# Transformer layers, adaptive-norm attention and pooling, then a 64-expert mixture-of-experts

A Trainium2 kernel in Tile, and a series of changes to it. Each change is traced through the code, then its result is given.

The kernel runs dense transformer layers on a 256 by 1024 residual `x`, kept in two-slot tag `x` of pool `xp`, and ends with a routed mixture of 64 experts. TensorE multiplies into PSUM, ScalarE and VectorE evacuate, many operands are split into a high and a low part, and Tile inserts the waits and assigns slots from each tag's first writes and releases. In the expert phase, `wp` holds the weights of `NB` experts, `select` and `gather` make the one-hot tiles and gathered tokens of four experts at a time, and the loop over `NP` pairs runs `stage_b` for pair `n` and `stage_a` for pair `n + 1`. Each expert takes up to 64 tokens on this path, and `overflow(n, nv)` handles the rest in nested `tc.If` blocks for counts above 64, 128 and 192. All results accumulate in the four PSUM tiles `acc`, which the final loop combines with `x`.

## The inputs

The reference program's inputs, by name, type and shape:

~~~text
x: float32 [1, 256, 1024]
ln_gain: float32 [2, 2, 1024]
ln_bias: float32 [2, 2, 1024]
mlp_w_up: float32 [2, 1024, 4096]
mlp_w_down: float32 [2, 4096, 1024]
w_in_even: float32 [1, 1024, 2840]
w_out_even: float32 [1, 1024, 1024]
diff_lambda: float32 [1, 4, 64]
diff_subln: float32 [1, 128]
nsa_pe: float32 [1, 2, 32, 64]
nsa_cmp_w1: float32 [1, 2, 2048, 256]
nsa_cmp_b1: float32 [1, 2, 256]
nsa_cmp_w2: float32 [1, 2, 256, 64]
w_in_odd: float32 [1, 1024, 3088]
fox_f_bias: float32 [1, 16]
w_out_odd: float32 [1, 1024, 1024]
c_2: float32 [1, 1024]
ctx_2: float32 [1, 256, 1024]
c_ctx_2: float32 [1024]
w_ada_2: float32 [1, 1024, 6144]
b_ada_2: float32 [1, 6144]
norm1_g_2: float32 [1, 1024]
norm2_g_2: float32 [1, 1024]
w_in_2: float32 [1, 1024, 1280]
attn_sink_2: float32 [1, 8]
pool_w_2: float32 [1, 4, 128, 128]
pool_scale_2: float32 [1, 512]
w_out_2: float32 [1, 1024, 1024]
w_router_2: float32 [1, 1024, 64]
router_bias_2: float32 [1, 64]
w_gate_2: float32 [1, 64, 1024, 256]
w_up_2: float32 [1, 64, 1024, 256]
w_down_2: float32 [1, 64, 256, 1024]
ws_gate_2: float32 [1, 1024, 256]
ws_up_2: float32 [1, 1024, 256]
ws_down_2: float32 [1, 256, 1024]
final_g_2: float32 [1024]
~~~

## The kernel

This version passes the check below. Parts that the changes do not touch are left out, as marked.

~~~python
import math
from contextlib import ExitStack
import numpy as np
import concourse.bass as bass
import concourse.tile as tile
from concourse import mybir
from concourse._compat import with_exitstack
F32 = mybir.dt.float32
F32R = mybir.dt.float32r
BF16 = mybir.dt.bfloat16
I32 = mybir.dt.int32
AF = mybir.ActivationFunctionType
ALU = mybir.AluOpType
AX = mybir.AxisListType
P = 128
S = 256
D = 1024
ALPHA = 4.0 ** 0.25
NEG = -1e30
NE = 64
def constants():
    c = {}
# ... lines 23 to 33 left out
    col = np.tile(np.arange(64), 4).astype(np.float32)
# ... lines 35 to 47 left out
    U = (np.arange(S)[:, None] <= np.arange(S)[None]).astype(np.float32)
# ... lines 49 to 63 left out
def tile_net(ctx: ExitStack, tc: tile.TileContext, a, out, dbg=None):
# ... lines 65 to 67 left out
    def dump(name, ap):
        if dbg and name in dbg:
            sy.dma_start(dbg[name], ap)
    def bc(ap, *shape):
        return ap.to_broadcast(list(shape))
    cp = ctx.enter_context(tc.tile_pool(name="cp", bufs=1))
    PSUM = bass.MemoryType.PSUM
    pmm = ctx.enter_context(tc.tile_pool(name="pmm", bufs=2, space=PSUM))
    ptp = ctx.enter_context(tc.tile_pool(name="ptp", bufs=2, space=PSUM))
    sm = ctx.enter_context(tc.tile_pool(name="sm", bufs=4))
    xp = ctx.enter_context(tc.tile_pool(name="xp", bufs=2))
    cur = {}
    def ps(tag):
        pool = {"mm": pmm, "tp": ptp}.get(tag) or cur[tag]
        return pool.tile([P, 512], F32, tag=tag, name="ps_" + tag)
    class psum_phase:
        def __init__(self, **tags):
            self.tags = tags
        def __enter__(self):
            self.es = ExitStack()
            cur.clear()
            for t, n in self.tags.items():
                cur[t] = self.es.enter_context(tc.tile_pool(name="p" + t, bufs=n, space=PSUM))
        def __exit__(self, *e):
            self.es.close()
    ident = cp.tile([P, P], F32, name="ident")
# ... lines 94 to 96 left out
    identb = cp.tile([P, P], BF16, name="identb")
    ve.tensor_copy(identb, ident)
    eps5 = cp.tile([P, 2], F32, name="eps5")
    ve.memset(eps5[:, 0:1], 1e-5)
    ve.memset(eps5[:, 1:2], 1e-6)
    x = xp.tile([P, 2, D], F32, tag="x", name="x0")
    for tb in range(2):
        sy.dma_start(x[:, tb], x_in[tb * P:(tb + 1) * P, :])
    def const(name, shape, src=None):
        t = cp.tile(shape, F32, name="c_" + name)
        sy.dma_start(t, a[name] if src is None else src)
        return t
    rope = const("rope", [P, 2, 32])
# ... lines 110 to 113 left out
    maskb = cp.tile([P, 2, P], BF16, name="maskb")
    ve.tensor_copy(maskb, masks)
    dense = ctx.enter_context(ExitStack())
    xtp = dense.enter_context(tc.tile_pool(name="xtp", bufs=1))
    raw = dense.enter_context(tc.tile_pool(name="raw", bufs=4))
    hlp = dense.enter_context(tc.tile_pool(name="hlp", bufs=3))
    def load(src, k, n):
        t = raw.tile([P, k, n], F32, tag="raw", name="raw")
        sy.dma_start(t, src)
        return t
    def split(v, k, n):
        h = hlp.tile([P, k, n], F32R, tag="wh", name="wh")
        l = hlp.tile([P, k, n], F32R, tag="wl", name="wl")
        se.activation(h, v, AF.Copy)
        ve.tensor_tensor(l, v, h.bitcast(F32), op=ALU.subtract)
        return h, l
    def mm3(o, xh, xl, wh, wl, start, stop):
        te.matmul(o, xh, wh, start=start, stop=False, skip_group_check=True)
        te.matmul(o, xl, wh, start=False, stop=False, skip_group_check=True)
        te.matmul(o, xh, wl, start=False, stop=stop, skip_group_check=True)
# ... lines 134 to 146 left out
    def split_T(xx, xh, xl):
        for tb in range(2):
            for q in range(2):
                b = ps("tp")
                for j in range(4):
                    te.transpose(b[:, j * P:(j + 1) * P], xx[:, tb, (4 * q + j) * P:(4 * q + j + 1) * P], ident)
                hv = xh[:, 4 * q:4 * q + 4, tb * P:(tb + 1) * P]
                bv = b.rearrange("p (j t) -> p j t", j=4)
                se.activation(hv, bv, AF.Copy)
                ve.tensor_tensor(xl[:, 4 * q:4 * q + 4, tb * P:(tb + 1) * P], bv, hv.bitcast(F32), op=ALU.subtract)
    def xT_tiles():
        xh = xtp.tile([P, 8, S], F32R, tag="xh", name="xh")
        xl = xtp.tile([P, 8, S], F32R, tag="xl", name="xl")
        return xh, xl
    lns = ctx.enter_context(ExitStack())
    lnp = lns.enter_context(tc.tile_pool(name="lnp", bufs=1))
    def load_ln(layer, i):
        g = lnp.tile([P, D], F32, tag="lng", name="lng")
        b = lnp.tile([P, D], F32, tag="lnb", name="lnb")
        sy.dma_start(g, bc(a["ln_gain"][layer, i:i + 1, :], P, D))
        sy.dma_start(b, bc(a["ln_bias"][layer, i:i + 1, :], P, D))
        return g, b
    def ln(acc, xx, gb):
        g, b = gb
        y = xp.tile([P, 2, D], F32, tag="x", name="xn")
        for tb in range(2):
            st = sm.tile([P, 2, 6], F32, tag="st", name="st")
            for hf in range(2):
                s = slice(hf * 512, hf * 512 + 512)
                ve.scalar_tensor_tensor(y[:, tb, s], xx[:, tb, s], ALPHA, acc[tb][hf], op0=ALU.mult, op1=ALU.add)
                ve.bn_stats(st[:, hf], y[:, tb, s])
            mv = sm.tile([P, 4], F32, tag="mv", name="mv")
            ve.bn_aggr(mv[:, 0:2], st)
            se.activation(mv[:, 2:3], mv[:, 1:2], AF.Sqrt, bias=eps5[:, 0:1])
            ve.reciprocal(mv[:, 3:4], mv[:, 2:3])
# ... lines 182 to 185 left out
    def mlp(xh, xl, wup, wdn, mp):
        acc = [[ps("acc") for _ in range(2)] for _ in range(2)]
        def up(c):
            bk = [ps("mm"), ps("mm")]
            for r in range(2):
                t = load(wup[r * 512:(r + 1) * 512, c * 512:(c + 1) * 512].rearrange("(k p) f -> p k f", p=P), 4, 512)
                for hf in range(2):
                    wh, wl = split(t[:, 2 * hf:2 * hf + 2, :], 2, 512)
                    for k in range(2):
                        kt = 4 * r + 2 * hf + k
                        for fb in range(4):
                            o = bk[fb // 2][:, (fb % 2) * S:(fb % 2) * S + S]
                            f = slice(fb * P, fb * P + P)
                            st = kt == 0 and fb % 2 == 0
                            te.matmul(o, wh[:, k, f], xh[:, kt, :], start=st, stop=False, skip_group_check=True)
                            te.matmul(o, wh[:, k, f], xl[:, kt, :], start=False, stop=False, skip_group_check=True)
                            te.matmul(o, wl[:, k, f], xh[:, kt, :], start=False, stop=kt == 7, skip_group_check=True)
            hh = mp.tile([P, 4, S], F32R, tag="hh", name="hh")
            hl = mp.tile([P, 4, S], F32R, tag="hl", name="hl")
            for i in range(2):
                rr = mp.tile([P, 512], F32, tag="rr", name="rr")
                sq = mp.tile([P, 512], F32, tag="sq", name="sq")
# ... lines 208 to 213 left out
        def down(c, hh, hl):
            for r in range(2):
                r0 = c * 512 + r * 256
                t = load(wdn[r0:r0 + 256, :].rearrange("(k p) f -> p k f", p=P), 2, D)
                for k in range(2):
                    fb = 2 * r + k
                    wh, wl = split(t[:, k, :].rearrange("p (a b) -> p a b", a=2), 2, 512)
                    for tb in range(2):
                        s = slice(tb * P, tb * P + P)
                        for hf in range(2):
                            mm3(acc[tb][hf], hh[:, fb, s], hl[:, fb, s], wh[:, hf, :], wl[:, hf, :],
                                c == 0 and fb == 0, c == 7 and fb == 3)
# ... lines 226 to 233 left out
    def out_part(mh, ml, w, hf, r, pt, first, last):
        t = load(w[r * 512:(r + 1) * 512, hf * 512:(hf + 1) * 512].rearrange("(k p) f -> p k f", p=P), 4, 512)
        for h2 in range(2):
            wh, wl = split(t[:, 2 * h2:2 * h2 + 2, :], 2, 512)
            for k in range(2):
                kt = 4 * r + 2 * h2 + k
                for tb in range(2):
                    s = slice(tb * P, tb * P + P)
                    mm3(pt[tb], mh[:, kt, s], ml[:, kt, s], wh[:, k, :], wl[:, k, :],
                        first and h2 == 0 and k == 0, last and h2 == 1 and k == 1)
    def rope16(v, H, tb, ap):
        t = ap.tile([P, 8, 16], F32, tag="ropet", name="ropet")
        r = rope[:, tb]
        ge.tensor_tensor(t[:, :H, 0:8], v[:, :, 8:16], bc(r[:, None, 16:24], P, H, 8), op=ALU.mult)
        ge.tensor_tensor(t[:, :H, 8:16], v[:, :, 0:8], bc(r[:, None, 24:32], P, H, 8), op=ALU.mult)
        ge.tensor_tensor(v[:, :, 0:16], v[:, :, 0:16], bc(r[:, None, 0:16], P, H, 16), op=ALU.mult)
        ge.tensor_tensor(v[:, :, 0:16], v[:, :, 0:16], t[:, :H, :], op=ALU.add)
    def to_T(dst, src, n, tb, eng):
        b = ps("tp")
        for j in range(n):
            te.transpose(b[:, j * P:(j + 1) * P], src[:, j * P:(j + 1) * P], ident)
        bv = b[:, :n * P].rearrange("p (j t) -> p j t", j=n)
        o = dst[:, :, tb * P:(tb + 1) * P]
        if eng is se:
            se.copy(o, bv)
        else:
            ve.tensor_copy(o, bv)
    def scores(q, k0, k1, ap, extra=None):
        pt = ap.tile([P, 2, 384], F32, tag="pt", name="pt")
        l = sm.tile([P, 2, 2], F32, tag="l", name="l")
        m = sm.tile([P, 2, 4], F32, tag="m", name="m")
# ... lines 265 to 281 left out
    def p_T(pv, ap, eng):
        b = ps("tp")
        for j in range(3):
            te.transpose(b[:, j * P:(j + 1) * P], pv[:, j * P:(j + 1) * P], ident)
        t = ap.tile([P, 384], F32, tag="pT", name="pT")
        if eng is se:
            se.copy(t, b[:, :384])
        else:
            ve.tensor_copy(t, b[:, :384])
        return t
    def hl_evac(b, mh, ml):
        se.activation(mh, b, AF.Copy)
        ve.tensor_tensor(ml, b, mh.bitcast(F32), op=ALU.subtract)
    def pv_pair(b, pts, v, start):
        for tb in range(2):
            for h in range(2):
                o = b[h * 64:h * 64 + 64, tb * P:S]
                te.matmul(o, v(h, tb), pts[h][:, tb * S:tb * S + S - tb * P], start=start and tb == 0, stop=False,
                          skip_group_check=True)
    xh, xl = xT_tiles()
    split_T(x, xh, xl)
    W = a["w_in_even"][0]
    def mix_tiles(mixp):
        return (mixp.tile([P, 8, S], F32R, tag="mh", name="mh"), mixp.tile([P, 8, S], F32R, tag="ml", name="ml"))
    with ExitStack() as es:
        mh, ml = mix_tiles(es.enter_context(tc.tile_pool(name="mix0", bufs=1)))
        ap = es.enter_context(tc.tile_pool(name="at0", bufs=2))
        a1 = es.enter_context(tc.tile_pool(name="at0s", bufs=1))
        gb = load_ln(0, 0)
        pe_sb = a1.tile([32, P], F32, name="pe_sb")
        sy.dma_start(pe_sb, a["nsa_pe"][0].rearrange("j (a b) d -> (j a) (b d)", b=2))
        b1_sb = a1.tile([64, 256], F32, name="b1_sb")
        for j in range(2):
            sy.dma_start(b1_sb[32 * j:32 * j + 32, :], bc(a["nsa_cmp_b1"][0, j:j + 1, :], 32, 256))
        w2_sb = a1.tile([P, 2, 2, 64], F32, name="w2_sb")
        sy.dma_start(w2_sb, a["nsa_cmp_w2"][0].rearrange("j (k p) d -> p j k d", p=P))
        lp = a1.tile([P, 256], F32, name="lp")
        sy.dma_start(lp, bc(a["diff_lambda"][0:1].rearrange("o a b -> o (a b)"), P, 256))
        g08 = a1.tile([P, P], F32, name="g08")
        sy.dma_start(g08, bc(a["diff_subln"][0:1, :], P, P))
        ve.tensor_scalar(g08, g08, 0.8, None, op0=ALU.mult)
        lt = sm.tile([P, 2, 64], F32, tag="lt", name="lt", bufs=1)
        lpv = lp.rearrange("p (a b c) -> p a b c", a=2, b=2)
        ve.tensor_mul(lt, lpv[:, :, 0, :], lpv[:, :, 1, :])
        ls = sm.tile([P, 4], F32, tag="ls", name="ls", bufs=1)
# ... lines 327 to 330 left out
        peT = a1.tile([P, 2, 16], F32, name="peT")
# ... lines 332 to 340 left out
        for br in ("s", "w"):
            kT[br] = a1.tile([P, 2, S], F32, name="kT" + br)
            v_sb[br] = a1.tile([P, 2, P], F32, name="v" + br)
        def kv_branch(br, psrc, tb):
            kd = ap.tile([P, 2, 2, 64], F32, tag="kd", name="kd")
            ve.tensor_copy(kd, bc(psrc[:, 0:128].rearrange("p (g d) -> p g d", g=2)[:, :, None, :], P, 2, 2, 64))
            rope16(kd.rearrange("p g e d -> p (g e) d"), 4, tb, ap)
            se.copy(v_sb[br][:, tb, :], psrc[:, 128:256])
            to_T(kT[br], kd.rearrange("p g e d -> p (g e d)"), 2, tb, ve)
        CT = [a1.tile([P, 16, 2, 16], F32, name=f"CT{j}") for j in range(2)]
        ptc = [ps("s") for _ in range(2)]
        for tb in range(2):
            h = ap.tile([P, 4, 2, 64], F32, tag="hc", name="hc")
# ... lines 354 to 370 left out
        gate = a1.tile([P, 2, 24], F32, name="gate")
# ... lines 372 to 377 left out
        def qk_chunk(c0, scale, name):
            pt = proj(xh, xl, W, c0, 512)
            T = a1.tile([P, 4, S], F32, name=name)
            for tb in range(2):
                h = ap.tile([P, 8, 64], F32, tag="hq", name="hq")
                se.activation(h.rearrange("p h d -> p (h d)"), pt[tb], AF.Copy, scale=scale)
                rope16(h, 8, tb, ap)
                to_T(T, h.rearrange("p h d -> p (h d)"), 4, tb, ve)
            return T
# ... lines 387 to 394 left out
        hid = a1.tile([64, 256], F32, name="hid")
# ... lines 396 to 400 left out
        hidT = a1.tile([P, 2, 32], F32, name="hidT")
        hidR = a1.tile([P, 2, 2, 4, 16], F32, name="hidR")
# ... lines 403 to 413 left out
        vblk = a1.tile([P, 8, 64], F32, name="vblk")
        ve.tensor_tensor(vblk, bc(b2[:, None, 0:64], P, 8, 64), bc(blk[:, :, None], P, 8, 64), op=ALU.mult)
        kcs = a1.tile([32, 2, 64], F32, name="kcs")
        ve.tensor_copy(kcs, bc(b[:32, None, 0:64], 32, 2, 64))
        kct = a1.tile([32, 2, 16], F32, name="kct")
# ... lines 419 to 424 left out
        kcT = a1.tile([P, 32], F32, name="kcT")
        ve.tensor_copy(kcT, b[:, 0:32])
        pcT = a1.tile([P, S], F32, name="pcT")
        for tb in range(2):
# ... lines 429 to 433 left out
            sc = ap.tile([P, 8, 16], F32, tag="scm", name="scm")
            r = sm.tile([P, 2, 8], F32, tag="scr", name="scr")
# ... lines 436 to 448 left out
        def nsa_pair(p):
# ... lines 450 to 453 left out
            for bi, br in ((1, "s"), (2, "w")):
                pt, l = scores(qnT[:, p], kT[br][:, g], kT[br][:, g], ap)
                f = sm.tile([P, 2, 2], F32, tag="f", name="f")
# ... lines 457 to 459 left out
                for h in range(2):
                    ve.tensor_scalar(pt[:, h, 0:P], pt[:, h, 0:P], f[:, 0, h:h + 1], None, op0=ALU.mult)
                    ve.tensor_scalar(pt[:, h, P:384], pt[:, h, P:384], f[:, 1, h:h + 1], None, op0=ALU.mult)
                    pts.append(p_T(pt[:, h], ap, se if h else ve))
                pv_pair(o, pts, lambda h, tb: v_sb[br][:, tb, g * 64:(g + 1) * 64], False)
            hl_evac(o[:, :S], mh[:, 4 + p, :], ml[:, 4 + p, :])
        def diff_head(h, ob, va):
            pt, l = scores(qaT[:, h], kaT[:, h], kaT[:, h], ap)
            f = sm.tile([P, 2, 2], F32, tag="f", name="f")
# ... lines 469 to 483 left out
        va = a1.tile([P, 2, 512], F32, name="va")
# ... lines 485 to 495 left out
        for qb in range(2):
            sq = ap.tile([P, 512], F32, tag="osq", name="osq")
            se.activation(sq, ob[qb], AF.Square)
            r = sm.tile([P, 4], F32, tag="orr", name="orr")
# ... lines 500 to 502 left out
            on = ap.tile([P, 512], F32, tag="on", name="on")
# ... lines 504 to 512 left out
        if dbg and "mix0" in dbg:
            mt = a1.tile([P, 8, S], F32, name="mt")
            ve.tensor_add(mt, mh.bitcast(F32), ml.bitcast(F32))
            dump("mix0", mt)
        with psum_phase(acc=2):
            out_part(mh, ml, wo, 0, 0, acc0, False, True)
            acc1 = [ps("acc"), ps("acc")]
# ... lines 520 to 525 left out
    def mlp_layer(layer, x):
        gb = load_ln(layer, 1)
        xh, xl = xT_tiles()
        split_T(x, xh, xl)
        with tc.tile_pool(name="mp", bufs=2) as mp, psum_phase(acc=4):
            acc = mlp(xh, xl, a["mlp_w_up"][layer], a["mlp_w_down"][layer], mp)
            return ln(acc, x, gb)
    x = mlp_layer(0, x)
# ... lines 534 to 536 left out
    mo1 = ctx.enter_context(tc.tile_pool(name="mo1", bufs=1, side="right"))
    xgh = mo1.tile([P, 2, 8, P], F32R, name="xgh")
    xgl = mo1.tile([P, 2, 8, P], F32R, name="xgl")
    Rr = mo1.tile([P, 2, S], F32R, name="Rr")
    posm = mo1.tile([P, 2, NE], F32, name="posm")
    cnt = mo1.tile([1, 32], I32, name="cnt")
    iota = mo1.tile([P, 5, NE], F32, name="iota")
    ge.iota(iota, pattern=[[NE, 5], [1, NE]], base=0, channel_multiplier=0, allow_small_or_imprecise_dtypes=True)
    Gm = mo1.tile([P, D], F32, name="Gm")
    bps = ctx.enter_context(ExitStack())
    bp = bps.enter_context(tc.tile_pool(name="bp", bufs=1, side="right"))
    identr = bp.tile([P, P], F32R, name="identr")
    ve.tensor_copy(identr, ident)
    kTa = bp.tile([P, 2, 512], F32, name="kTa")
    vall = bp.tile([P, 4, P], F32, name="vall")
    nsink = bp.tile([P, 8], F32, name="nsink")
    sy.dma_start(nsink, bc(a["attn_sink_2"][0:1, :], P, 8))
    ve.tensor_scalar(nsink, nsink, -1.0, None, op0=ALU.mult)
    modrow = [bp.tile([P, 512], F32, name=f"mod{g}") for g in range(3)]
    sT = bp.tile([P, 8, 32], F32, name="sT")
    cs = bp.tile([16, 3, P], F32, name="cs")
# ... lines 558 to 567 left out
    def ada(g, wp):
        bt = wp.tile([P, 512], F32, tag="adab", name="adab")
# ... lines 570 to 574 left out
        for kt in range(8):
            t = wp.tile([P, 2048], F32, tag="adaw", name="adaw", bufs=2)
# ... lines 577 to 596 left out
    def mod_affine(isc, ish, src, gname, wp):
        A = wp.tile([P, D], F32, tag=f"A{src}", name="A")
        B = wp.tile([P, D], F32, tag=f"B{src}", name="B")
        sy.dma_start(A, bc(a[gname][0:1, :], P, D))
        for i, b in enumerate(mod_bcast(isc, src)):
            s = slice(i * 512, (i + 1) * 512)
            ve.scalar_tensor_tensor(A[:, s], b, 1.0, A[:, s], op0=ALU.add, op1=ALU.mult)
        for i, b in enumerate(mod_bcast(ish, src)):
            se.copy(B[:, i * 512:(i + 1) * 512], b)
        return A, B
    def rms_mod(xx, A, B, hx, wp):
        for tb in range(2):
            scr = wp.tile([P, D], F32, tag="rscr", name="rscr")
            r = sm.tile([P, 2], F32, tag="rms", name="rms")
            se.activation(scr, xx[:, tb], AF.Square, accum_out=r[:, 0:1])
            se.activation(r[:, 0:1], r[:, 0:1], AF.Sqrt, bias=eps5[:, 1:2], scale=1.0 / D)
            ve.reciprocal(r[:, 1:2], r[:, 0:1])
            ve.scalar_tensor_tensor(hx[:, tb], xx[:, tb], r[:, 1:2], A, op0=ALU.mult, op1=ALU.mult)
            ve.tensor_add(hx[:, tb], hx[:, tb], B)
    Wi = a["w_in_2"][0]
    def kv2(pt, slot, rope_fn, wp):
        for tb in range(2):
            kd = wp.tile([P, 2, 2, 64], F32, tag="kd", name="kd")
            ve.tensor_copy(kd, bc(pt[tb][:, 0:128].rearrange("p (g d) -> p g d", g=2)[:, :, None, :], P, 2, 2, 64))
            if rope_fn:
                rope_fn(kd.rearrange("p g e d -> p (g e) d"), 4, tb)
            se.copy(vall[:, 2 * slot + tb, :], pt[tb][:, 128:256])
            to_T(kTa[:, :, slot * S:(slot + 1) * S], kd.rearrange("p g e d -> p (g e d)"), 2, tb, ve)
    with tc.tile_pool(name="cx", bufs=1) as wp, psum_phase(acc=4):
        ada(0, wp)
        A, B = mod_affine(1, 0, 1, "norm1_g_2", wp)
        cx = wp.tile([P, 2, D], F32, name="cx")
# ... lines 629 to 636 left out
    W = a["w_in_odd"][0]
    with ExitStack() as es:
        mh, ml = mix_tiles(es.enter_context(tc.tile_pool(name="mix1", bufs=1)))
        ap = es.enter_context(tc.tile_pool(name="at1", bufs=2))
        a1 = es.enter_context(tc.tile_pool(name="at1s", bufs=1))
        gb = load_ln(1, 0)
        wf = a1.tile([P, 8, 16], F32, name="wf")
        sy.dma_start(wf, W[:, 3072:3088].rearrange("(k p) f -> p k f", p=P))
        wfh = a1.tile([P, 8, 16], F32R, name="wfh")
        wfl = a1.tile([P, 8, 16], F32R, name="wfl")
        se.activation(wfh, wf, AF.Copy)
        ve.tensor_tensor(wfl, wf, wfh.bitcast(F32), op=ALU.subtract)
        fb = a1.tile([P, 16], F32, name="fb")
        sy.dma_start(fb, bc(a["fox_f_bias"][0:1, :], P, 16))
        cum = a1.tile([P, 2, S], F32, name="cum")
# ... lines 652 to 660 left out
        z = a1.tile([P, 6, 32], F32, name="z")
# ... lines 662 to 678 left out
        zero = a1.tile([P, S], F32, name="zero")
        ge.memset(zero, 0.0)
        CK = a1.tile([P, S], F32R, name="CK")
# ... lines 682 to 684 left out
        E = a1.tile([P, 16], F32R, name="E")
        ve.tensor_tensor(E, ident[:, 0:16], ident[:, 32:48], op=ALU.add)
        va = a1.tile([P, 2, D], F32, name="fva")
        fqT = [a1.tile([P, 4, S], F32, name=f"fq{i}") for i in range(2)]
        fkT = [a1.tile([P, 4, S], F32, name=f"fk{i}") for i in range(2)]
        for half in range(2):
            for T, c0, sc_ in ((fqT, 0, 0.125), (fkT, 1024, 1.0)):
                pt = proj(xh, xl, W, c0 + half * 512, 512)
                for tb in range(2):
                    h = ap.tile([P, 512], F32, tag="hq", name="hq")
# ... lines 695 to 699 left out
            for p4 in range(4):
                p = half * 4 + p4
                def extra(b, h):
                    e = bc(E[:, 2 * p + h:2 * p + h + 1], P, P)
                    te.matmul(b[:, 0:P], e, CK[:, 0:P], start=False, stop=False, skip_group_check=True)
                    te.matmul(b[:, P:384], e, CK, start=False, stop=False, skip_group_check=True)
                pt, l = scores(fqT[half][:, p4], fkT[half][:, p4], fkT[half][:, p4], ap, extra)
                f = sm.tile([P, 2, 2], F32, tag="f", name="f")
                ve.reciprocal(f, l)
                pts = []
                for h in range(2):
                    ve.tensor_scalar(pt[:, h, 0:P], pt[:, h, 0:P], f[:, 0, h:h + 1], None, op0=ALU.mult)
                    ve.tensor_scalar(pt[:, h, P:384], pt[:, h, P:384], f[:, 1, h:h + 1], None, op0=ALU.mult)
                    pts.append(p_T(pt[:, h], ap, se if h else ve))
                o = ps("o")
                pv_pair(o, pts, lambda h, tb: va[:, tb, (2 * p + h) * 64:(2 * p + h + 1) * 64], True)
# ... lines 716 to 719 left out
        pa.__exit__()
        with psum_phase(acc=2):
            out_part(mh, ml, wo, 0, 1, acc0, False, True)
            acc1 = [ps("acc"), ps("acc")]
# ... lines 724 to 727 left out
    with tc.tile_pool(name="ad", bufs=1) as wp:
# ... lines 729 to 735 left out
    with tc.tile_pool(name="hx", bufs=1) as wp:
        A, B = mod_affine(1, 0, 0, "norm1_g_2", wp)
        hx = wp.tile([P, 2, D], F32, name="hx")
# ... lines 739 to 741 left out
    with ExitStack() as es:
        mh, ml = mix_tiles(es.enter_context(tc.tile_pool(name="mix2", bufs=1)))
        ap = es.enter_context(tc.tile_pool(name="at2", bufs=2))
        a1 = es.enter_context(tc.tile_pool(name="at2s", bufs=1))
        pa = psum_phase(s=3, o=1)
        pa.__enter__()
        ropex = a1.tile([P, 2, 64], F32, name="ropex")
        sy.dma_start(ropex, a["ropex"])
        band = a1.tile([P, 2, 4 * S], F32, name="band")
        sy.dma_start(band, a["band"])
        rcnt = a1.tile([P, 4, S], F32, name="rcnt")
        sy.dma_start(rcnt.rearrange("p g t -> p (g t)"), bc(a["rcnt"], P, 4 * S))
        pw = a1.tile([P, 4, P], F32, name="pw")
        sy.dma_start(pw, a["pool_w_2"][0].rearrange("g c d -> c g d"))
        psc = a1.tile([4, P], F32, name="psc")
        sy.dma_start(psc, a["pool_scale_2"][0].rearrange("(g p) -> g p", p=P))
        psT = a1.tile([P, 4], F32, name="psT")
# ... lines 759 to 761 left out
        def ropex_fn(v, H, tb):
# ... lines 763 to 767 left out
            t = ap.tile([P, 2, 8, 2, 16], F32, tag="rx", name="rx")
# ... lines 769 to 775 left out
        qT = a1.tile([P, 4, S], F32, name="qT")
        pt = proj(xh, xl, Wi, 0, 512)
        for tb in range(2):
            h = ap.tile([P, 8, 64], F32, tag="hq", name="hq")
# ... lines 780 to 782 left out
        for p in range(4):
            g = p // 2
            PT = [ap.tile([P, 4, S], F32, tag=f"PT{h}", name="PT") for h in range(2)]
            for qb in range(2):
                bs = [ps("s"), ps("s")]
                m = sm.tile([P, 2], F32, tag="m2", name="m2")
                l = sm.tile([P, 3, 2], F32, tag="l2", name="l2")
                pt = ap.tile([P, 2, 512], F32, tag="pt", name="pt")
                for h in range(2):
                    sl = slice(h * 64, h * 64 + 64)
                    te.matmul(bs[h], qT[sl, p, qb * P:(qb + 1) * P], kTa[sl, g, :], start=True, stop=False,
                              skip_group_check=True)
                off = S + (P if qb == 0 else 0)
                for h in range(2):
                    te.matmul(bs[h][:, off:off + P], identb, maskb[:, qb, :], start=False, stop=True,
# ... lines 798 to 806 left out
                for h in range(2):
# ... lines 808 to 812 left out
                    if h:
                        se.copy(dst, b.rearrange("p (k q) -> p k q", k=4))
                    else:
                        ve.tensor_copy(dst, b.rearrange("p (k q) -> p k q", k=4))
            o = ps("o")
# ... lines 818 to 822 left out
        psb = a1.tile([P, 2, 512], F32, name="psb")
# ... lines 824 to 826 left out
        for g in range(4):
# ... lines 828 to 830 left out
            d = ap.tile([P, S], F32, tag="pd", name="pd")
# ... lines 832 to 841 left out
        with psum_phase(acc=2):
# ... lines 843 to 848 left out
            x5 = xp.tile([P, 2, D], F32, tag="x", name="x5")
# ... lines 850 to 856 left out
    acc_p = moe.enter_context(tc.tile_pool(name="pacc", bufs=4, space=PSUM))
    acc = [[acc_p.tile([P, 512], F32, tag="acc", name="acc") for _ in range(2)] for _ in range(2)]
    with ExitStack() as es:
        a1 = es.enter_context(tc.tile_pool(name="rt", bufs=1))
        A, B = mod_affine(4, 3, 0, "norm2_g_2", a1)
        for i, b in enumerate(mod_bcast(5, 0)):
            se.copy(Gm[:, i * 512:(i + 1) * 512], b)
        hx = a1.tile([P, 2, D], F32, name="hx2")
# ... lines 865 to 872 left out
        wr = a1.tile([P, 8, NE], F32, name="wr")
        sy.dma_start(wr, a["w_router_2"][0].rearrange("(k p) e -> p k e", p=P))
        rb = a1.tile([P, NE], F32, name="rb")
        sy.dma_start(rb, bc(a["router_bias_2"][0:1, :], P, NE))
        wrh = a1.tile([P, 8, NE], F32R, name="wrh")
        wrl = a1.tile([P, 8, NE], F32R, name="wrl")
# ... lines 879 to 886 left out
        sc = a1.tile([P, 2, NE], F32, name="rsc")
        se.activation(sc, lg[:, 0:128].rearrange("p (t e) -> p t e", t=2), AF.Sigmoid)
        bi = a1.tile([P, 2, NE], F32, name="rbi")
        ve.tensor_tensor(bi, sc, bc(rb[:, None, :], P, 2, NE), op=ALU.add)
        bg = bi.rearrange("p t (g e) -> p (t g) e", e=8)
        m = a1.tile([P, 4, 16], F32, name="rm")
        eq = a1.tile([P, 16, 8], F32, name="req")
# ... lines 894 to 901 left out
        gs = a1.tile([P, 2, 16], F32, name="rgs")
# ... lines 903 to 905 left out
        v8 = a1.tile([P, 2, 8], F32, name="rv8")
        gr = a1.tile([P, 2, 16], F32, name="rgr")
        mask = a1.tile([P, 2, NE], F32, name="rmask")
# ... lines 909 to 919 left out
        gt = a1.tile([P, 2, NE], F32, name="rgt")
        rs = a1.tile([P, 2], F32, name="rrs")
        ve.tensor_tensor(gt, sc, mask, op=ALU.mult)
        ve.tensor_reduce(rs, gt, axis=AX.X, op=ALU.add)
        ve.reciprocal(rs, rs)
        for tb in range(2):
            ve.tensor_scalar(gt[:, tb], gt[:, tb], rs[:, tb:tb + 1], 2.5, op0=ALU.mult, op1=ALU.mult)
            se.activation(Rr[:, tb, 0:P], ident, AF.Copy)
        se.activation(Rr[:, :, P:P + NE], gt, AF.Copy)
        ve.tensor_tensor(Rr[:, :, P + NE:S], gt, Rr[:, :, P:P + NE].bitcast(F32), op=ALU.subtract)
        mkb = a1.tile([P, 2, NE], BF16, name="mkb")
        ve.tensor_copy(mkb, mask)
        tri = a1.tile([P, P], BF16, name="tri")
        ones = a1.tile([P, P], BF16, name="ones")
        ge.memset(ones, 1.0)
        ge.affine_select(out=tri, in_=ones, compare_op=ALU.is_gt, fill=0.0, base=0, pattern=[[1, P]],
                         channel_multiplier=-1)
        pq = ps("tp")
        te.matmul(pq[:, 0:NE], tri, mkb[:, 0], start=True, stop=True, skip_group_check=True)
        te.matmul(pq[:, NE:2 * NE], ones, mkb[:, 0], start=True, stop=False, skip_group_check=True)
        te.matmul(pq[:, NE:2 * NE], tri, mkb[:, 1], start=False, stop=True, skip_group_check=True)
        te.matmul(pq[:1, 128:192], ones[:, 0:1], mkb[:, 0], start=True, stop=False, skip_group_check=True)
        te.matmul(pq[:1, 128:192], ones[:, 0:1], mkb[:, 1], start=False, stop=True, skip_group_check=True)
        ve.scalar_tensor_tensor(posm, pq[:, 0:128].rearrange("p (t e) -> p t e", t=2), 1.0, mask, op0=ALU.add, op1=ALU.mult)
        ve.tensor_scalar(posm, posm, 1.0, None, op0=ALU.subtract)
        cf = a1.tile([1, 32], F32, name="cf")
        ve.tensor_reduce(cf, pq[:1, 128:192].rearrange("p (a b) -> p a b", b=2), axis=AX.X, op=ALU.max)
        ve.tensor_copy(cnt, cf)
        ap = es.enter_context(tc.tile_pool(name="shp", bufs=2))
        pg = [ps("mm"), ps("mm")]
        for gi, wn in enumerate(("ws_gate_2", "ws_up_2")):
            t = load(a[wn][0].rearrange("(k p) f -> p k f", p=P), 8, S)
            for r in range(2):
                wh, wl = split(t[:, 4 * r:4 * r + 4, :], 4, S)
                for k in range(4):
                    for tb in range(2):
                        s = slice(tb * P, tb * P + P)
                        mm3(pg[tb][:, gi * S:(gi + 1) * S], xh[:, 4 * r + k, s], xl[:, 4 * r + k, s], wh[:, k, :], wl[:, k, :],
                            gi == 0 and r == 0 and k == 0, r == 1 and k == 3)
        hsh = a1.tile([P, 2, S], F32R, name="hsh")
        hsl = a1.tile([P, 2, S], F32R, name="hsl")
        for tb in range(2):
            sg = ap.tile([P, S], F32, tag="ssg", name="ssg")
            se.activation(sg, pg[tb][:, 0:S], AF.Silu)
            ve.tensor_tensor(sg, sg, pg[tb][:, S:512], op=ALU.mult)
            b = ps("tp")
            for k in range(2):
                te.transpose(b[:, k * P:(k + 1) * P], sg[:, k * P:(k + 1) * P], ident)
            hl_evac(b[:, 0:S].rearrange("p (k t) -> p k t", k=2), hsh[:, :, tb * P:(tb + 1) * P], hsl[:, :, tb * P:(tb + 1) * P])
        t = load(a["ws_down_2"][0].rearrange("(k p) f -> p k f", p=P), 2, D)
        for k in range(2):
            wh, wl = split(t[:, k, :].rearrange("p (a b) -> p a b", a=2), 2, 512)
            for tb in range(2):
                s = slice(tb * P, tb * P + P)
                for hf in range(2):
                    mm3(acc[tb][hf], hsh[:, k, s], hsl[:, k, s], wh[:, hf, :], wl[:, hf, :], k == 0, False)
    dense.close()
    bps.close()
    NB = 4
    wes = ctx.enter_context(ExitStack())
    wp = wes.enter_context(tc.tile_pool(name="wp", bufs=NB))
    mp = wes.enter_context(tc.tile_pool(name="mop", bufs=2))
    def expert_w(e):
        w = wp.tile([P, 2, 8, S], F32, tag="wgu", name="wgu")
        sy.dma_start(w[:, 0], a["w_gate_2"][0, e].rearrange("(p j) f -> p j f", j=8))
        sy.dma_start(w[:, 1], a["w_up_2"][0, e].rearrange("(p j) f -> p j f", j=8))
        d = wp.tile([P, 2, D], F32, tag="wd", name="wd")
        sy.dma_start(d, a["w_down_2"][0, e].rearrange("(p j) f -> p j f", j=2))
        return w, d
    def select(e0):
        sel = mp.tile([P, 2, 4, NE], F32R, tag="sel", name="sel")
        for tb in range(2):
            ve.tensor_tensor(sel[:, tb], bc(iota[:, 0, None, :], P, 4, NE),
                             bc(posm[:, tb, e0:e0 + 4, None], P, 4, NE), op=ALU.is_equal)
        return sel
    def select2(e0, r, sfx=""):
        sel = mp.tile([P, 2, 4, NE], F32R, tag="sel" + sfx, name="selo", bufs=1 if sfx else 2)
        for tb in range(2):
            for i in range(2):
                ve.tensor_tensor(sel[:, tb, 2 * i:2 * i + 2], bc(iota[:, r + i, None, :], P, 2, NE),
                                 bc(posm[:, tb, e0:e0 + 2, None], P, 2, NE), op=ALU.is_equal)
        return sel
    def gather(sel, n, sfx=""):
        xe = mp.tile([P, 8, n * NE], F32, tag="xe" + sfx, name="xe", bufs=1 if sfx else 2)
        for j2 in range(4):
            b = ps("tp")
            for j in range(2):
                o = b[:, j * S:(j + 1) * S]
                for tb in range(2):
                    rhs = sel[:, tb].rearrange("p e s -> p (e s)")
                    te.matmul(o, xgh[:, tb, 2 * j2 + j, :], rhs, start=tb == 0, stop=False)
                    te.matmul(o, xgl[:, tb, 2 * j2 + j, :], rhs, start=False, stop=tb == 1)
            bv = b.rearrange("p (j n) -> p j n", j=2)
            if j2 % 2:
                se.copy(xe[:, 2 * j2:2 * j2 + 2], bv)
            else:
                ve.tensor_copy(xe[:, 2 * j2:2 * j2 + 2], bv)
        return xe
    def stage_a(e0, sel, xe, q, W, sfx=""):
        b = ps("tp")
        for tb in range(2):
            te.matmul(b[:, tb * S:(tb + 1) * S], sel[:, tb, 2 * q:2 * q + 2].rearrange("p e s -> p (e s)"), Rr[:, tb, :],
                      start=True, stop=True)
        bv = b.rearrange("p (t n) -> p t n", t=2)
        sT_ = mp.tile([P, 2, P], F32R, tag="selT" + sfx, name="selT", bufs=1 if sfx else 2)
        se.activation(sT_, bv[:, :, 0:P], AF.Copy)
        gsl = mp.tile([P, 1], F32, tag="gsl" + sfx, name="gsl")
        for h in range(2):
            hs = slice(64 * h, 64 * h + 64)
            gvw = bv[hs, :, P:S].rearrange("p t (l e) -> p t l e", l=2)[:, :, :, e0 + h]
            ve.tensor_reduce(gsl[hs], gvw, axis=AX.XY, op=ALU.add)
        gu = ps("mm")
        for j in range(8):
            for h in range(2):
                te.matmul(gu[64 * h:64 * h + 64, :], xe[:, j, (2 * q + h) * NE:(2 * q + h + 1) * NE], W[h][0][:, :, j, :],
                          start=j == 0, stop=j == 7, skip_group_check=True)
        sg = mp.tile([P, S], F32, tag="sg", name="sg", bufs=1)
        se.activation(sg, gu[:, 0:S], AF.Silu)
        hh = mp.tile([P, 2, P], F32, tag="hh2" + sfx, name="hh2", bufs=1 if sfx else 2)
        ve.tensor_tensor(hh.rearrange("p j q -> p q j"), sg.rearrange("p (q j) -> p q j", j=2),
                         gu[:, S:512].rearrange("p (q j) -> p q j", j=2), op=ALU.mult)
        return sT_, gsl, hh
    def stage_b(sT_, gsl, hh, W, sfx=""):
        b = ps("tp")
        for j in range(2):
            te.transpose(b[:, j * P:(j + 1) * P], hh[:, j, :], ident)
        hT = mp.tile([P, 2, P], F32, tag="hT2", name="hT2", bufs=1)
        se.copy(hT, b[:, 0:S].rearrange("p (j n) -> p j n", j=2))
        for hf in range(2):
            y = ps("mm")
            for j in range(2):
                for h in range(2):
                    te.matmul(y[64 * h:64 * h + 64, :], hT[:, j, 64 * h:64 * h + 64],
                              W[h][1][:, j, hf * 512:(hf + 1) * 512], start=j == 0, stop=j == 1, skip_group_check=True)
            yh = mp.tile([P, 512], F32R, tag="yh", name="yh")
            yl = mp.tile([P, 512], F32R, tag="yl", name="yl")
            se.activation(yh, y, AF.Copy, scale=gsl)
            ve.scalar_tensor_tensor(yl, y, gsl, yh.bitcast(F32), op0=ALU.mult, op1=ALU.subtract)
            for tb in range(2):
                te.matmul(acc[tb][hf], sT_[:, tb, :], yh, start=False, stop=False, skip_group_check=True)
                te.matmul(acc[tb][hf], sT_[:, tb, :], yl, start=False, stop=True, skip_group_check=True)
    NP = NE // 2
    W = {}
    def load_w(e):
        if e < NE:
            W.setdefault(e // 2, []).append(expert_w(e))
    def overflow(n, nv):
        e0 = 2 * n
        with tc.If(nv > 64):
            sel = select2(e0, 1, "o")
            xe = gather(sel, 4, "o")
            st = stage_a(e0, sel, xe, 0, W[n], "o")
            stage_b(*st, W[n], "o")
            with tc.If(nv > 128):
                st = stage_a(e0, sel, xe, 1, W[n], "o")
                stage_b(*st, W[n], "o")
            with tc.If(nv > 192):
                sel = select2(e0, 3, "o")
                xe = gather(sel, 4, "o")
                st = stage_a(e0, sel, xe, 0, W[n], "o")
                stage_b(*st, W[n], "o")
    for e in range(NB):
        load_w(e)
    sels = {0: select(0)}
    xes = {0: gather(sels[0], 4)}
    st = stage_a(0, sels[0], xes[0], 0, W[0])
    for n in range(NP):
        stage_b(*st, W[n])
        if n + 1 < NP:
            q = (n + 1) // 2
            st = stage_a(2 * n + 2, sels[q], xes[q], (n + 1) % 2, W[n + 1])
        if n % 2 == 0 and n + 2 < NP:
            q = n // 2 + 1
            sels[q] = select(4 * q)
            xes[q] = gather(sels[q], 4)
        tc.no_sync_barrier()
        nv = nc.values_load(cnt[0:1, n:n + 1], min_val=0, max_val=256)
        overflow(n, nv)
        tc.no_sync_barrier()
        load_w(2 * n + NB)
        load_w(2 * n + 1 + NB)
    wes.close()
    fin = moe.enter_context(tc.tile_pool(name="fin", bufs=2))
    fg = fin.tile([P, D], F32, tag="fg", name="fg", bufs=1)
    sy.dma_start(fg, bc(a["final_g_2"][None, :], P, D))
    for tb in range(2):
        y = fin.tile([P, D], F32, tag="fy", name="fy")
        r = sm.tile([P, 2], F32, tag="rms", name="rms")
        for hf in range(2):
            s = slice(hf * 512, (hf + 1) * 512)
            ve.tensor_tensor(y[:, s], acc[tb][hf], Gm[:, s], op=ALU.mult)
            ve.tensor_add(y[:, s], y[:, s], x[:, tb, s])
        scr = fin.tile([P, D], F32, tag="fs", name="fs")
        se.activation(scr, y, AF.Square, accum_out=r[:, 0:1])
        se.activation(r[:, 0:1], r[:, 0:1], AF.Sqrt, bias=eps5[:, 1:2], scale=1.0 / D)
        ve.reciprocal(r[:, 1:2], r[:, 0:1])
        ve.scalar_tensor_tensor(y, y, r[:, 1:2], fg, op0=ALU.mult, op1=ALU.mult)
        sy.dma_start(out[0, tb * P:(tb + 1) * P, :], y)
_INS = ['x', 'ln_gain', 'ln_bias', 'mlp_w_up', 'mlp_w_down', 'w_in_even', 'w_out_even', 'diff_lambda', 'diff_subln',
        'nsa_pe', 'nsa_cmp_w1', 'nsa_cmp_b1', 'nsa_cmp_w2', 'w_in_odd', 'fox_f_bias', 'w_out_odd', 'c_2', 'ctx_2',
        'c_ctx_2', 'w_ada_2', 'b_ada_2', 'norm1_g_2', 'norm2_g_2', 'w_in_2', 'attn_sink_2', 'pool_w_2',
        'pool_scale_2', 'w_out_2', 'w_router_2', 'router_bias_2', 'w_gate_2', 'w_up_2', 'w_down_2', 'ws_gate_2',
        'ws_up_2', 'ws_down_2', 'final_g_2']
_OUTS = [((1, 256, 1024), 'float32')]
def kernel(**inputs):
    import concourse.bacc as _bacc
    import concourse.tile as _tile
    from concourse import mybir as _mybir
    from concourse.bass_utils import run_bass_kernel_spmd as _run
    nc = _bacc.Bacc("TRN2", target_bir_lowering=False, num_devices=1)
    arrays, args = {}, {}
    data = {name: np.ascontiguousarray(inputs[name]) for name in _INS}
    data.update(constants())
    for name, a in data.items():
        arrays[f"in_{name}_dram"] = a
        args[name] = nc.dram_tensor(f"in_{name}_dram", a.shape, _mybir.dt.from_np(a.dtype), kind="ExternalInput").ap()
    outs = []
    for i, (shape, dtype) in enumerate(_OUTS):
        dt = _mybir.dt.from_np(np.dtype(dtype))
        outs.append(nc.dram_tensor(f"out_{i}_dram", shape, dt, kind="ExternalOutput").ap())
    with _tile.TileContext(nc) as tc:
        tile_net(tc, args, outs[0])
    r = _run(nc, [arrays], core_ids=[0])
    return r.results[0]["out_0_dram"]
~~~

## The check

Each version is built for the chip and then run in the instruction-level simulator with its race detector on. The run must end, and the outputs must be finite and agree with the reference within bounds. A version can fail by a data race (a PSUM bank conflict among them), a semaphore race, a deadlock, NaN or inf, wrong values, a read of memory that it has not written, or a refusal by the build. The simulator fills memory that was never written with NaN and refuses most reads of bytes that still belong to an earlier tile. Tile gives a tile its slot at its first write; tiles of one tag take their slots in the order in which the code first writes them, while other ready work may be reordered; a deadlock over slots is found when the kernel is built.

## Change 1, to the kernel above

~~~diff
--- before.py
+++ after.py
@@ -1073,11 +1073,11 @@
             with tc.If(nv > 128):
                 st = stage_a(e0, sel, xe, 1, W[n], "o")
                 stage_b(*st, W[n], "o")
-            with tc.If(nv > 192):
-                sel = select2(e0, 3, "o")
-                xe = gather(sel, 4, "o")
-                st = stage_a(e0, sel, xe, 0, W[n], "o")
-                stage_b(*st, W[n], "o")
+                with tc.If(nv > 192):
+                    sel = select2(e0, 3)
+                    xe = gather(sel, 4)
+                    st = stage_a(e0, sel, xe, 0, W[n], "o")
+                    stage_b(*st, W[n], "o")
     for e in range(NB):
         load_w(e)
     sels = {0: select(0)}
~~~

The change moves the `nv > 192` block of `overflow` inside the `nv > 128` block and drops the "o" suffix from its `select2` and `gather`, so those tiles use the two-slot tags `sel` and `xe`. Two things are to be checked: whether `sel` and `xe` each have a free slot while `sels[q]` and `xes[q]` are live, and whether the nested condition runs for the same counts as before.

Tags `sel` and `xe` have two slots each: `select` takes the `bufs=2` of `mop`, and `select2` and `gather` without a suffix pass 2 themselves. The main loop writes one tile of each per four experts. At even `n`, `stage_a` for pair `n + 1` makes the last reads of `sels[n // 2]` and `xes[n // 2]`, and then, while `n + 2 < NP`, `select(4 * q)` and `gather` write the next ones; at odd `n` none is written. The reads of pair `n + 1` need experts `2n + 2` and `2n + 3`, whose loads precede `overflow(n)`, so they do not wait for it. At every `overflow(n)`, at most one tile of each tag still has a reader ahead. A `tc.If` is scheduled as one unit, and the body under `nv > 64` holds one `sel` and one `xe` tile, both written under `nv > 192`. One slot is needed and one is free. The first round keeps `selo` and `xeo` to itself.

`nv > 192` implies `nv > 128`, so counts 193 to 256 still reach the third round, and `select2(e0, 3)` with half 0 compares `posm` with 192 to 255. The names `sel` and `xe` are rebound only after `stage_a(e0, sel, xe, 1, W[n], "o")` has used the first round's tiles, so every token is served once.

Verdict: it passes the check.

Result: the version passed the check.

## Change 2, on top of change 1

~~~diff
--- before.py
+++ after.py
@@ -975,7 +975,7 @@
                     mm3(acc[tb][hf], hsh[:, k, s], hsl[:, k, s], wh[:, hf, :], wl[:, hf, :], k == 0, False)
     dense.close()
     bps.close()
-    NB = 4
+    NB = 5
     wes = ctx.enter_context(ExitStack())
     wp = wes.enter_context(tc.tile_pool(name="wp", bufs=NB))
     mp = wes.enter_context(tc.tile_pool(name="mop", bufs=2))
@@ -992,15 +992,15 @@
             ve.tensor_tensor(sel[:, tb], bc(iota[:, 0, None, :], P, 4, NE),
                              bc(posm[:, tb, e0:e0 + 4, None], P, 4, NE), op=ALU.is_equal)
         return sel
-    def select2(e0, r, sfx=""):
-        sel = mp.tile([P, 2, 4, NE], F32R, tag="sel" + sfx, name="selo", bufs=1 if sfx else 2)
+    def select2(e0, r):
+        sel = mp.tile([P, 2, 4, NE], F32R, tag="sel", name="selo")
         for tb in range(2):
             for i in range(2):
                 ve.tensor_tensor(sel[:, tb, 2 * i:2 * i + 2], bc(iota[:, r + i, None, :], P, 2, NE),
                                  bc(posm[:, tb, e0:e0 + 2, None], P, 2, NE), op=ALU.is_equal)
         return sel
-    def gather(sel, n, sfx=""):
-        xe = mp.tile([P, 8, n * NE], F32, tag="xe" + sfx, name="xe", bufs=1 if sfx else 2)
+    def gather(sel, n):
+        xe = mp.tile([P, 8, n * NE], F32, tag="xe", name="xe")
         for j2 in range(4):
             b = ps("tp")
             for j in range(2):
@@ -1066,8 +1066,8 @@
     def overflow(n, nv):
         e0 = 2 * n
         with tc.If(nv > 64):
-            sel = select2(e0, 1, "o")
-            xe = gather(sel, 4, "o")
+            sel = select2(e0, 1)
+            xe = gather(sel, 4)
             st = stage_a(e0, sel, xe, 0, W[n], "o")
             stage_b(*st, W[n], "o")
             with tc.If(nv > 128):
~~~

The change raises `NB` from 4 to 5 and makes every `select2` and `gather` in `overflow` use the two-slot tags `sel` and `xe`. Two things are to be checked: whether `wp` with five buffers fits in SBUF beside `mp` and the pools still open, and whether the innermost `sel` and `xe` find a slot beside the outer block's tiles and `sels[q]`, `xes[q]`.

One `wgu` tile takes 16 KiB per partition and one `wd` tile 8 KiB, so five buffers take 120 KiB. `mop` loses `selo` and `xeo`, 10 KiB, and takes about 36 KiB. With 16 KiB for `xp` and 24 KiB for `mo1`, the sum is about 196 KiB of the roughly 208 KiB that the Trainium skill's "SBUF — State Buffer" calls usable. About 12 KiB is left for the small tiles of the other pools, so size is not the likely obstacle.

The body of `tc.If(nv > 64)` now writes two tiles of tag `sel`: `select2(e0, 1)` and, innermost, `select2(e0, 3)`. The `nv > 128` block is one unit that reads the first and contains the second, so both slots are needed before the outer block starts.

At `overflow(0, nv)`, `sels[1]` holds one. Its readers, `stage_a` for pairs 2 and 3, need experts 4 to 7. Experts 0 to 4 fill `wp`, and expert 5 needs expert 0's slot, which this block still reads through `W[0]`. The block waits for `sels[1]`, and `sels[1]` waits for the block. Tag `xe` stands in the same circle, but `sel` is first.

Verdict: it deadlocks.

Result: the version deadlocked.

~~~text
DeadlockException: Deadlock detected!
Tile selo_7986 (needed by I-7985, BassTileConditionalBlock from kernel.py::1068) is waiting for a slot of tag 'sel' of pool 'mop' (bufs=2); only 1 of that tag's slots is held (by sel_7926), but this control-flow block can't start until as many are free as its body uses.
If the tiles on a line above must be live at the same time, raise bufs= for their tag or give some of them another tag.
  line 1140, in kernel: with _tile.TileContext(nc) as tc:
~~~

## Change 3, on top of change 1

~~~diff
--- before.py
+++ after.py
@@ -992,15 +992,15 @@
             ve.tensor_tensor(sel[:, tb], bc(iota[:, 0, None, :], P, 4, NE),
                              bc(posm[:, tb, e0:e0 + 4, None], P, 4, NE), op=ALU.is_equal)
         return sel
-    def select2(e0, r, sfx=""):
-        sel = mp.tile([P, 2, 4, NE], F32R, tag="sel" + sfx, name="selo", bufs=1 if sfx else 2)
+    def select2(e0, r):
+        sel = mp.tile([P, 2, 4, NE], F32R, tag="sel", name="selo")
         for tb in range(2):
             for i in range(2):
                 ve.tensor_tensor(sel[:, tb, 2 * i:2 * i + 2], bc(iota[:, r + i, None, :], P, 2, NE),
                                  bc(posm[:, tb, e0:e0 + 2, None], P, 2, NE), op=ALU.is_equal)
         return sel
-    def gather(sel, n, sfx=""):
-        xe = mp.tile([P, 8, n * NE], F32, tag="xe" + sfx, name="xe", bufs=1 if sfx else 2)
+    def gather(sel, n):
+        xe = mp.tile([P, 8, n * NE], F32, tag="xe", name="xe")
         for j2 in range(4):
             b = ps("tp")
             for j in range(2):
@@ -1066,8 +1066,8 @@
     def overflow(n, nv):
         e0 = 2 * n
         with tc.If(nv > 64):
-            sel = select2(e0, 1, "o")
-            xe = gather(sel, 4, "o")
+            sel = select2(e0, 1)
+            xe = gather(sel, 4)
             st = stage_a(e0, sel, xe, 0, W[n], "o")
             stage_b(*st, W[n], "o")
             with tc.If(nv > 128):
~~~

The change removes the suffix parameter from `select2` and `gather`, so the first overflow round also takes its tiles from the two-slot tags `sel` and `xe`. Two things are to be checked: whether the outer round's `sel` and `xe` are released before the nested `nv > 192` round first writes its own, and whether `sels[q]` and `xes[q]` stay intact for the next main-path `stage_a`.

`select2(e0, 1)` writes a `sel` tile in the body of `tc.If(nv > 64)`, and `stage_a(e0, sel, xe, 1, W[n], "o")` under `nv > 128` reads it. The `nv > 192` block, which writes a second `sel` tile, lies inside that same `nv > 128` block. A `tc.If` is one unit to the scheduler, so the outer tile is held across the unit that writes the inner one. The body needs two `sel` slots, and `bufs=2` gives the tag two in all.

`sels[q]` stays intact because it holds its slot until its readers are done. At `overflow(0, nv)`, `sels[0]` has had its last read in `stage_a` for pair 1, but `sels[1]` has just been written and waits for `stage_a` of pairs 2 and 3. One slot is free.

Pair 2 reads experts 4 and 5. With `NB = 4`, experts 0 to 3 fill `wp`, and the two newcomers need the slots of experts 0 and 1, which `overflow(0, nv)` reads as `W[0]`. The block waits for `sels[1]`'s slot, `sels[1]` for `W[2]`, and `W[2]` for the block. `xe` has the same counts, one line later.

Verdict: it deadlocks.

Result: the version deadlocked.

~~~text
DeadlockException: Deadlock detected!
Tile selo_7981 (needed by I-7980, BassTileConditionalBlock from kernel.py::1068) is waiting for a slot of tag 'sel' of pool 'mop' (bufs=2); only 1 of that tag's slots is held (by sel_7921), but this control-flow block can't start until as many are free as its body uses.
If the tiles on a line above must be live at the same time, raise bufs= for their tag or give some of them another tag.
  line 1140, in kernel: with _tile.TileContext(nc) as tc:
~~~

## Change 4, to the kernel above

~~~diff
--- before.py
+++ after.py
@@ -1066,8 +1066,8 @@
     def overflow(n, nv):
         e0 = 2 * n
         with tc.If(nv > 64):
-            sel = select2(e0, 1, "o")
-            xe = gather(sel, 4, "o")
+            sel = select2(e0, 1)
+            xe = gather(sel, 4)
             st = stage_a(e0, sel, xe, 0, W[n], "o")
             stage_b(*st, W[n], "o")
             with tc.If(nv > 128):
~~~

The change drops the "o" suffix from the first `select2` and `gather` in `overflow`, leaving the `nv > 192` round on tags `selo` and `xeo`. Two things are to be checked: whether `sel` and `xe` have a slot for the overflow tiles while `sels[q]` and `xes[q]` are live, and whether the overflow tiles keep their slots until `stage_a` under `nv > 128` has read them.

Tags `sel` and `xe` have two slots each: `select` takes the `bufs=2` of `mop`, and `select2` and `gather` without a suffix pass 2 themselves. At `overflow(n)` with even `n`, `stage_a` for pair `n + 1` has already made the last reads of `sels[n // 2]` and `xes[n // 2]`, and only the tiles just made for the next four experts wait for readers. The weights of pair `n + 1` are loaded before `overflow(n)`, so those last reads do not wait for it. With odd `n` below 31, `sels[(n + 1) // 2]` waits for its second half to be read, and no other is live. The body of `tc.If(nv > 64)` writes one `sel` and one `xe` tile, so the block needs one slot of each and finds it.

The second round is `stage_a(e0, sel, xe, 1, W[n], "o")` inside `tc.If(nv > 128)`. A release depends on all accessors, so that read keeps both tiles. No `sel` or `xe` tile is first written between `gather(sel, 4)` and it: the third round takes `selo` and `xeo`, each now with one tile for its one slot, and the main path's next `select` follows the whole block. The names are rebound only under `nv > 192`, after that read, so each round reads its own tokens.

Verdict: it passes the check.

Result: the version passed the check.
